# A change to a kernel

A Trainium2 kernel in Tile for eight cores. Each change is traced through the code before it is run; then its result is given, and at the end why.

## The inputs

From the reference program:

~~~python
D_MODEL = 4096
BATCH = 1
SEQ = 512
DEPTH = 1
N_MEM = 256
D_MIX = D_MODEL
HEAD_DIM = 128
ATT_WIDTH = D_MIX // 2
ATT_HEADS = ATT_WIDTH // HEAD_DIM
ATT_KV_HEADS = 4
KV_WIDTH = ATT_KV_HEADS * HEAD_DIM
WINDOW = 128
BLOCK = 128
ROPE_THETA = 500000.0
ROT_DIM = HEAD_DIM // 4
LRU_WIDTH = D_MIX // 4
LRU_BLOCKS = 8
LRU_BLOCK_DIM = LRU_WIDTH // LRU_BLOCKS
CONV_WIDTH = 4
CONV_PAD = (2, 1)
LRU_C = 8.0
MEM_HEADS = 4
MEM_WIDTH = D_MIX // 4
MEM_HEAD_DIM = MEM_WIDTH // MEM_HEADS
EPS = 1e-6
SPLIT_WIDTHS = [ATT_WIDTH, KV_WIDTH, KV_WIDTH, LRU_WIDTH, MEM_WIDTH, ATT_WIDTH, LRU_WIDTH, MEM_WIDTH]
IN_WIDTH = sum(SPLIT_WIDTHS)
kernel_name = "hymba_bidir_swa_rglru_memxattn"
_drawn_inputs = setup_float32
def setup_float32(seed: int = 0) -> dict:
    key = jax.random.key(0)
    ks = jax.random.split(key, 20)
    f32 = jnp.float32
    nrm = lambda k, shape, scale: jax.random.normal(k, shape, f32) * scale
    gain = lambda k, shape: 1.0 + 0.1 * jax.random.normal(k, shape, f32)
    u = jax.random.uniform(ks[11], (DEPTH, 2, LRU_WIDTH), f32, 0.9, 0.999)
    a0 = jnp.power(u, 1.0 / LRU_C)
    lam = jnp.log(a0) - jnp.log1p(-a0)
    return {
        "x": nrm(ks[0], (BATCH, SEQ, D_MODEL), 1.0),
        "mem": nrm(ks[1], (BATCH, N_MEM, D_MODEL), 1.0),
        "pre_norm_gain": gain(ks[2], (DEPTH, D_MODEL)),
        "w_in": nrm(ks[3], (DEPTH, D_MODEL, IN_WIDTH), D_MODEL ** -0.5),
        "att_sink": nrm(ks[4], (DEPTH, ATT_HEADS), 0.5),
        "conv_w": nrm(ks[5], (DEPTH, CONV_WIDTH, LRU_WIDTH), CONV_WIDTH ** -0.5),
        "conv_b": nrm(ks[6], (DEPTH, LRU_WIDTH), 0.02),
        "lru_w_a": nrm(ks[7], (DEPTH, 2, LRU_BLOCKS, LRU_BLOCK_DIM, LRU_BLOCK_DIM), LRU_BLOCK_DIM ** -0.5),
        "lru_b_a": nrm(ks[8], (DEPTH, 2, LRU_WIDTH), 0.02),
        "lru_w_x": nrm(ks[9], (DEPTH, 2, LRU_BLOCKS, LRU_BLOCK_DIM, LRU_BLOCK_DIM), LRU_BLOCK_DIM ** -0.5),
        "lru_b_x": nrm(ks[10], (DEPTH, 2, LRU_WIDTH), 0.02),
        "lru_lambda": lam,
        "mem_norm_gain": gain(ks[12], (DEPTH, D_MODEL)),
        "w_mem_kv": nrm(ks[13], (DEPTH, D_MODEL, 2 * MEM_WIDTH), D_MODEL ** -0.5),
        "att_out_gain": gain(ks[14], (DEPTH, ATT_WIDTH)),
        "lru_out_gain": gain(ks[15], (DEPTH, LRU_WIDTH)),
        "mem_out_gain": gain(ks[16], (DEPTH, MEM_WIDTH)),
        "w_out": nrm(ks[17], (DEPTH, D_MIX, D_MODEL), D_MIX ** -0.5),
        "post_norm_gain": gain(ks[18], (DEPTH, D_MODEL)),
    }
def setup_float32(seed=0):
    import zlib
    import numpy as np
    out = dict(_drawn_inputs(seed))
    spreads = {}
    factors = {'att_sink': 8.0, 'lru_b_a': 38.373, 'lru_b_x': 23.35}
    for name, (base, spread) in spreads.items():
        noise = np.random.default_rng([zlib.crc32(name.encode()), seed]).standard_normal(out[name].shape)
        drawn = base * np.exp(spread * noise) if base else spread * noise
        out[name] = __import__('jax').numpy.asarray(drawn.astype(out[name].dtype))
    for name, factor in factors.items():
        out[name] = (out[name] * factor).astype(out[name].dtype)
    return out
def setup_inputs():
    return {k: jnp.asarray(v).astype(jnp.bfloat16) for k, v in setup_float32(0).items()}
~~~

## The kernel

This version passes the check below.

~~~python
import numpy as np
from concourse import mybir, bass
from concourse.libnrt import PhysicalAddress, get_dma_mask_from_physical, logical_to_physical_core_id
AX = ("core_a", "core_b", "hbm")
ACT = mybir.ActivationFunctionType
OP = mybir.AluOpType
AXL = mybir.AxisListType
RING = 11
def input_shard_spec():
    return {
        "x": (None, None, AX),
        "mem": (None, None, AX),
        "pre_norm_gain": (None, AX),
        "mem_norm_gain": (None, AX),
        "att_sink": (None, AX),
        "conv_w": (None, None, AX),
        "conv_b": (None, AX),
        "lru_w_a": (None, None, AX, None, None),
        "lru_b_a": (None, None, AX),
        "lru_w_x": (None, None, AX, None, None),
        "lru_b_x": (None, None, AX),
        "lru_lambda": (None, None, AX),
        "att_out_gain": (None, AX),
        "lru_out_gain": (None, AX),
        "mem_out_gain": (None, AX),
        "w_out": (None, None, AX),
        "post_norm_gain": (None, AX),
    }
def _rope_tables():
    half = 16
    inv = np.power(np.float32(500000.0), -np.arange(half, dtype=np.float32) * 2.0 / 32)
    ang = np.arange(512, dtype=np.float32)[None, :] * inv[:, None]
    c, s = np.cos(ang), np.sin(ang)
    t = np.zeros((32, 2, 512), np.float32)
    t[:16, 0], t[16:, 0] = c, c
    t[:16, 1], t[16:, 1] = -s, s
    return t
def kernel(tc, ins, outs):
    nc = tc.nc
    bf = mybir.dt.bfloat16
    f32 = mybir.dt.float32
    out = outs[0]
    G8 = [list(range(8))]
    EPS = 1e-6
    pid = nc.partition_id()
    w_in, w_kv, w_out = ins["w_in"], ins["w_mem_kv"], ins["w_out"]
    V, S, P, T = nc.vector, nc.scalar, nc.gpsimd, nc.tensor
    rope_d = nc.inline_tensor(_rope_tables(), name="rope_tab")
    E = mybir.EngineType
    SYNC = mybir.DependencyInfo(mybir.DependencyClass.Sync, mybir.DependencyReason.DATA)
    chain = []
    def paced(ins, depth):
        if len(chain) >= depth:
            tc.add_manual_dep(ins.ins, chain[-depth].ins.name, SYNC, reason="paced loads")
        chain.append(ins)
        return ins
    with (tc.sbuf_pool(name="sb", bufs=1) as sb, tc.psum_pool(name="pa", bufs=5) as pa, tc.psum_pool(name="pm", bufs=3) as pm,
          tc.manual_schedule(engines={E.PE, E.DVE, E.Activation, E.Pool, E.SP})):
        def acc():
            return pa.tile([128, 512], f32, name="acc", tag="acc")
        def mis(shape, dt=f32):
            return pm.tile(shape, dt, name="mis", tag="mis")
        def b2(shape, name):
            return sb.tile(shape, bf, name=name, tag="b2", bufs=4)
        def k1(name):
            return sb.tile([128, 512], bf, name=name, tag="k1", bufs=4)
        def s4(shape, name):
            return sb.tile(shape, f32, name=name, tag="s4", bufs=5)
        def ring(shape, name):
            return sb.tile(shape, bf, name=name, tag="wring", bufs=RING)
        def wsrc(w, j, off, ncol):
            v = w[0, :, bass.ds(off, ncol)]
            return v.rearrange("(r j p) n -> j p r n", j=4, p=128)[j]
        def load256(w, name, j, off, depth=3):
            t = ring([128, 8, 256], f"{name}{j}")
            paced(nc.sync.dma_start(out=t[:], in_=wsrc(w, j, off, 256)), depth)
            return t
        def load128(tiles, name, j, off, depth=3):
            if j % 2 == 0:
                tiles.append(ring([128, 2, 8, 128], f"{name}{j}"))
            paced(nc.sync.dma_start(out=tiles[-1][:, j % 2], in_=wsrc(w_in, j, off, 128)), depth)
        warm = sb.tile([128, 512], bf, name="warm")
        V.memset(warm[:], 0.0)
        def warm_up(n):
            for _ in range(n):
                T.matmul(mis([128, 512])[:], warm[:, 0:128], warm[:], start=True, stop=True)
        warm_up(5)
        gv = sb.tile([4, 128], bf, name="gv")
        xs = sb.tile([128, 4, 512], bf, name="xs")
        xsrc = ins["x"][0].rearrange("(r p) n -> p r n", p=128)
        nc.sync.dma_start(out=xs[:, :, 0:256], in_=xsrc[:, :, 0:256])
        S.dma_start(out=gv[:], in_=ins["pre_norm_gain"][0].rearrange("(a n) -> a n", n=128))
        S.dma_start(out=xs[:, :, 256:512], in_=xsrc[:, :, 256:512])
        gm = sb.tile([128, 4], bf, name="gm")
        ms = b2([128, 2, 512], "ms")
        ident = sb.tile([128, 128], bf, name="ident")
        P.memset(ident[:], 0.0)
        P.affine_select(out=ident[:], in_=ident[:], compare_op=OP.not_equal, fill=1.0, base=0, pattern=[[-1, 128]], channel_multiplier=1)
        onesb = sb.tile([128, 1], bf, name="onesb")
        V.memset(onesb[:], 1.0)
        mhalf = sb.tile([128, 16], f32, name="mhalf")
        V.memset(mhalf[:], -0.5)
        warmed = sb.tile([128, 1], f32, name="warmed")
        ssx = sb.tile([128, 4], f32, name="ssx")
        ssm = sb.tile([128, 2], f32, name="ssm")
        xl = sb.tile([128, 516], f32, name="xl")
        V.memset(xl[:, 0:2], 0.0)
        V.memset(xl[:, 514:516], 0.0)
        wq, wza, wk, wx, wm = [], [], [], [], []
        wq.append(load256(w_in, "wq", 0, pid * 256))
        xTq = [sb.tile([128, 128], bf, name=f"xTq{r}") for r in range(4)]
        xTm = [None] + [k1(f"xTm{j}")[:] for j in range(1, 4)]
        memTm = b2([128, 4, 256], "memTm")
        vps = mis([128, 32], bf)
        T.transpose(vps[:, 0:4], gv[:], ident[0:4, 0:4])
        gT = sb.tile([128, 8], f32, name="gT")
        V.tensor_copy(gT[:, 0:4], vps[:, 0:4])
        for r in range(4):
            tp = mis([128, 128], bf)
            T.transpose(tp[:], xs[:, r, 0:128], ident[:])
            V.tensor_scalar(xTq[r][:], tp[:], gT[:, 0:1], None, OP.mult)
        for j in range(1, 4):
            tp = mis([128, 512], bf)
            for r in range(4):
                T.transpose(tp[:, r * 128:(r + 1) * 128], xs[:, r, j * 128:(j + 1) * 128], ident[:])
            V.tensor_scalar(xTm[j], tp[:], gT[:, j:j + 1], None, OP.mult)
        xT = [sb.tile([128, 8, 512], bf, name=f"xT{j}", tag="xT", bufs=4) for j in range(4)]
        memT = sb.tile([128, 8, 4, 256], bf, name="memT", tag="m16")
        ssall = sb.tile([128, 8, 4], f32, name="ssall")
        ssmall = sb.tile([128, 8, 2], f32, name="ssmall")
        kv = sb.tile([128, 2, 512], bf, name="kv")
        kq2 = sb.tile([128, 2, 512], bf, name="kq2")
        mkv2 = sb.tile([128, 2, 2, 256], bf, name="mkv2")
        c1 = tc.collective(replica_groups=G8, shared_outs=[t[:] for t in xT] + [ssall[:], ssmall[:], memT[:], kv[:], kq2[:], mkv2[:]], sems=14)
        cc = c1.__enter__()
        def bcast(k, dst, src, paced_depth=None):
            inc = cc.remote_dma_broadcast_einops(dst, src, remote_sem=cc.sems[k], repeat="R p f -> S p R f")
            trig = cc.last_trigger
            cc.wait_inc(cc.sems[k], inc, acquire=[dst])
            if paced_depth is not None:
                paced(trig, paced_depth)
        def bcast_parts(k, whole, parts, depth):
            inc = 0
            for a, (dst, src) in enumerate(parts):
                inc += cc.remote_dma_broadcast_einops(dst, src, remote_sem=cc.sems[k], repeat="R p f -> S p R f")
                paced(cc.last_trigger, depth + a)
            cc.wait_inc(cc.sems[k], inc, acquire=[whole])
        def at(arm, rank):
            phys = logical_to_physical_core_id(arm.logical - arm.logical % 8 + rank, arm.node_id_4) % 128
            return phys, PhysicalAddress.from_phys(phys, node_id=arm.node_id_4)
        def send(arm, rank, dst, src, sem):
            phys, to = at(arm, rank)
            mask = get_dma_mask_from_physical(int(arm) % 128, phys)
            cc.remote_dma(dst, src, remote_sem=sem, pid=to.pnc, routing_id=to.rid, dma_engine_mask=mask)
            return bin(mask).count("1")
        def pair_exchange(k, dst, src):
            for arm in tc.SwitchCoreId([E.Pool], n=128):
                me = arm.logical % 8
                got = sum(send(arm, r, dst[:, me % 2], src, cc.sems[k]) for r in (me ^ 1, me))
                assert got == 32, got
            cc.wait_inc(cc.sems[k], 32, acquire=[dst])
        for r in range(4):
            bcast((0, 10, 11, 12)[r], xT[0][:, :, r * 128:(r + 1) * 128], xTq[r][:], 99)
        wza.append(ring([128, 8, 256], "wza0"))
        for a in range(2):
            paced(nc.sync.dma_start(out=wza[0][:, 4 * a:4 * a + 4, :], in_=wsrc(w_in, 0, pid * 256 + 5120, 256)[:, 4 * a:4 * a + 4, :]), 3 + a)
        wq.append(load256(w_in, "wq", 1, pid * 256))
        for a in range(2):
            bcast((1, 13)[a], xT[1][:, :, a * 256:(a + 1) * 256], xTm[1][:, a * 256:(a + 1) * 256], 3 + a)
        wza.append(load256(w_in, "wza", 1, pid * 256 + 5120))
        wq.append(load256(w_in, "wq", 2, pid * 256))
        junk = sb.tile([128, 512], bf, name="junk")
        for r in range(4):
            S.activation(junk[:], xs[:, r, :], ACT.Square, accum_out=ssx[:, r:r + 1])
        bcast(4, ssall[:], ssx[:])
        def inv_rms(name, parts, count, n):
            t = sb.tile([128, n], f32, name=name)
            V.tensor_reduce(t[:], parts.rearrange("p r c -> p c r"), AXL.X, OP.add)
            V.tensor_scalar(t[:], t[:], 1.0 / count, EPS, OP.mult, OP.add)
            P.tensor_tensor(t[:], t[:], mhalf[:, 0:n], OP.pow)
            return t
        def to_columns(name, t, n):
            d = nc.dram_tensor(f"{name}_d", (n * 128,), f32, kind="Internal")
            S.dma_start(out=d[:].rearrange("(r p) -> p r", p=128), in_=t[:])
            c = sb.tile([128, n * 128], f32, name=name)
            S.dma_start(out=c[:], in_=d[:].rearrange("(a n) -> a n", a=1).to_broadcast([128, n * 128]))
            return c
        rbc = to_columns("rbc", inv_rms("rsx", ssall[:], 4096, 4), 4)
        bcast_parts(2, xT[2][:], [(xT[2][:, :, a * 256:(a + 1) * 256], xTm[2][:, a * 256:(a + 1) * 256]) for a in range(2)], 3)
        wza.append(load256(w_in, "wza", 2, pid * 256 + 5120))
        wq.append(load256(w_in, "wq", 3, pid * 256))
        bcast_parts(3, xT[3][:], [(xT[3][:, :, a * 256:(a + 1) * 256], xTm[3][:, a * 256:(a + 1) * 256]) for a in range(2)], 3)
        wza.append(load256(w_in, "wza", 3, pid * 256 + 5120))
        paced(nc.sync.dma_start(out=ms[:], in_=ins["mem"][0].rearrange("(r p) n -> p r n", p=128)), 3)
        for j in range(4):
            load128(wk, "wk", j, pid * 64 + (pid % 2) * 448 + 2048)
        for j in range(4):
            load128(wx, "wx", j, pid * 128 + 3072)
        def later(ins):
            tc.add_manual_dep(ins.ins, chain[15].ins.name, SYNC, reason="small loads behind the first broadcast")
        vec = sb.tile([128, 16], bf, name="vec")
        later(S.dma_start(out=gm[:], in_=ins["mem_norm_gain"][0].rearrange("(a n) -> n a", n=128)))
        rows = {}
        n = 0
        for key, cnt in (("conv_w", 4), ("conv_b", 1), ("lru_b_a", 2), ("lru_b_x", 2), ("lru_lambda", 2),
                         ("att_out_gain", 2), ("lru_out_gain", 1), ("mem_out_gain", 1)):
            rows[key] = n
            src = ins[key]
            src = src[0].rearrange("a n -> n a") if len(src.shape) == 3 else src[0].rearrange("(a n) -> n a", n=128)
            later(S.dma_start(out=vec[:, n:n + cnt], in_=src))
            n += cnt
        nvec = n
        rope = sb.tile([32, 2, 512], f32, name="rope")
        S.dma_start(out=rope[:], in_=rope_d[:])
        lw = sb.tile([128, 4, 128], bf, name="lw")
        S.dma_start(out=lw[:, 0:2, :], in_=ins["lru_w_a"][0, :, 0].rearrange("d i j -> i d j"))
        S.dma_start(out=lw[:, 2:4, :], in_=ins["lru_w_x"][0, :, 0].rearrange("d i j -> i d j"))
        sinkb = sb.tile([128, 2], bf, name="sinkb")
        S.dma_start(out=sinkb[:], in_=ins["att_sink"][0:1, :].to_broadcast([128, 2]))
        pgb = sb.tile([128, 512], bf, name="pgb")
        mask = sb.tile([128, 384], f32, name="mask")
        P.memset(mask[:], 0.0)
        P.affine_select(out=mask[:], in_=mask[:], compare_op=OP.is_ge, fill=-1e30, base=0, pattern=[[1, 384]], channel_multiplier=-1)
        P.affine_select(out=mask[:], in_=mask[:], compare_op=OP.is_ge, fill=-1e30, base=256, pattern=[[-1, 384]], channel_multiplier=1)
        ps = [acc() for _ in range(4)]
        def phase_a_z(j):
            for h in (range(8),) if j else (range(4), range(4, 8)):
                for i, R in [(i, R) for i in range(2) for R in h]:
                    T.matmul(ps[2 + i][:], wza[j][:, R, i * 128:(i + 1) * 128], xT[j][:, R, :], start=(j == 0 and R == 0), stop=(j == 3 and R == 7))
        def stream(lhs, src, dst, inserts=()):
            todo = dict(inserts)
            for n in range(32):
                if n in todo:
                    todo.pop(n)()
                j, R = divmod(n, 8)
                T.matmul(dst, lhs(j, R), src(j, R), start=(n == 0), stop=(n == 31))
            assert not todo, todo
        def xj(j, R):
            return xT[j][:, R, :]
        def stream_x(tiles, dst, inserts=()):
            stream(lambda j, R: tiles[j // 2][:, j % 2, R, :], xj, dst, inserts)
        def phase_a_cut(j, n, pieces=None):
            w = 512 // n
            for a in pieces or range(n):
                cs = slice(a * w, (a + 1) * w)
                for i in range(2):
                    for R in range(8):
                        T.matmul(ps[i][:, cs], wq[j][:, R, i * 128:(i + 1) * 128], xT[j][:, R, cs], start=(j == 0 and a == 0 and R == 0), stop=(j == 3 and a == n - 1 and R == 7))
        phase_a_cut(0, 4)
        phase_a_z(0)
        phase_a_cut(1, 2)
        phase_a_z(1)
        phase_a_cut(2, 2)
        phase_a_z(2)
        phase_a_cut(3, 2)
        V.tensor_copy(gT[:, 4:8], gm[:])
        for j2 in range(2):
            tp = mis([128, 2, 256], bf)
            for a in range(2):
                for r in range(2):
                    j = 2 * j2 + a
                    T.transpose(tp[:, a, r * 128:(r + 1) * 128], ms[:, r, j * 128:(j + 1) * 128], ident[:])
            for a in range(2):
                V.tensor_scalar(memTm[:, 2 * j2 + a, :], tp[:, a, :], gT[:, 4 + 2 * j2 + a:5 + 2 * j2 + a], None, OP.mult)
        for r in range(2):
            S.activation(junk[:], ms[:, r, :], ACT.Square, accum_out=ssm[:, r:r + 1])
        bcast(9, ssmall[:], ssm[:])
        rbm = to_columns("rbm", inv_rms("rsm", ssmall[:], 4096, 2), 2)
        qn = sb.tile([128, 2, 512], bf, name="qn")
        V.tensor_tensor(qn[:, 0, :], ps[0][:], rbc[:], OP.mult)
        V.tensor_tensor(qn[:, 1, :], ps[1][:], rbc[:], OP.mult)
        phase_a_z(3)
        def gate(z, dst, ysrc=None, hg=None):
            zz = s4([128, 2, 512], "zz")
            V.tensor_tensor(zz[:, 0, :], z, rbc[:], OP.mult)
            S.activation(zz[:, 1, :], zz[:, 0, :], ACT.Tanh, scale=0.5)
            if ysrc is None:
                V.scalar_tensor_tensor(dst, zz[:, 1, :], 1.0, zz[:, 0, :], OP.add, OP.mult)
            else:
                V.scalar_tensor_tensor(zz[:, 0, :], zz[:, 1, :], 1.0, zz[:, 0, :], OP.add, OP.mult)
                V.scalar_tensor_tensor(dst, ysrc, hg, zz[:, 0, :], OP.mult, OP.mult)
        shuf = [(i + 16) % 32 for i in range(32)]
        def do_rope(t):
            sh = sb.tile([32, 512], bf, name="rsh")
            a = sb.tile([32, 512], bf, name="rt1")
            V.stream_shuffle(sh[:], t[0:32, :], shuf)
            V.tensor_tensor(a[:], t[0:32, :], rope[:, 0, :], OP.mult)
            V.tensor_tensor(sh[:], sh[:], rope[:, 1, :], OP.mult)
            V.tensor_tensor(t[0:32, :], a[:], sh[:], OP.add)
        do_rope(qn[:, 0, :])
        do_rope(qn[:, 1, :])
        kvq = b2([128, 2, 512], "kvq")
        yga = b2([128, 2, 512], "yga")
        for h in range(2):
            gate(ps[2 + h][:], yga[:, h, :])
        vecT = sb.tile([128, 16], f32, name="vecT")
        V.tensor_copy(vecT[:, 0:nvec], vec[:, 0:nvec])
        kps = acc()
        stream_x(wk, kps[:])
        V.tensor_tensor(kvq[:, 0, :], kps[:], rbc[:], OP.mult)
        pair_exchange(5, kv[:], kvq[:, 0, :])
        def col(key, i=0):
            return vecT[:, rows[key] + i:rows[key] + i + 1]
        kT = kv[:, 0, :]
        lam = vecT[:, rows["lru_lambda"]:rows["lru_lambda"] + 2]
        sp = sb.tile([128, 8], f32, name="sp")
        V.tensor_scalar(sp[:, 0:2], lam, -1.0, None, OP.mult)
        V.tensor_tensor(sp[:, 2:4], lam, sp[:, 0:2], OP.min)
        S.activation(sp[:, 4:6], sp[:, 2:4], ACT.Exp)
        S.activation(sp[:, 6:8], sp[:, 4:6], ACT.Ln, bias=1.0)
        hvec = sb.tile([128, 16], f32, name="hvec")
        V.tensor_scalar(hvec[:, 0:nvec], vecT[:, 0:nvec], 0.5, None, OP.mult)
        def hcol(key, i=0):
            return hvec[:, rows[key] + i:rows[key] + i + 1]
        sinkf = sb.tile([128, 2], f32, name="sinkf")
        V.tensor_copy(sinkf[:], sinkb[:])
        for j in range(4):
            load128(wm, "wm", j, pid * 128 + 4096)
        wmk = []
        for j in range(4):
            if j == 0:
                bcast_parts(8, memT[:], [(memT[:, :, 2 * a:2 * a + 2, :].rearrange("p r j m -> p r (j m)"), memTm[:, 2 * a:2 * a + 2, :].rearrange("p j m -> p (j m)")) for a in range(2)], 3)
            wmk.append(load256(w_kv, "wmk", j, pid * 128 + (pid % 2) * 896))
        wzl = []
        for j in range(4):
            load128(wzl, "wzl", j, pid * 128 + 7168)
        wzm = []
        for j in range(4):
            load128(wzm, "wzm", j, pid * 128 + 8192)
        paced(nc.sync.dma_start(out=pgb[:], in_=ins["post_norm_gain"][0:1, :].to_broadcast([128, 512])), 3)
        pgh = sb.tile([128, 256], bf, name="pgh")
        xh = xs[:, 2:4, :].rearrange("p a (q n) -> p (a q) n", q=2)
        for h in range(2):
            ph, ch = slice(h * 64, h * 64 + 64), slice(h * 256, h * 256 + 256)
            later(S.dma_start(out=pgh[ph, :], in_=ins["post_norm_gain"][0:1, ch].to_broadcast([64, 256])))
            later(S.dma_start(out=xh[ph, :, :], in_=ins["x"][0, 256:512, ch].rearrange("(q p) n -> p q n", q=4)))
        wo = []
        for m in (4, 5, 0, 1, 2, 3, 6, 7):
            t = ring([128, 4, 512], f"wo{m}")
            src = w_out[0, m * 512:(m + 1) * 512, :].rearrange("(a p) n -> p a n", p=128)
            cuts = (0, 2, 4) if m in (0, 1, 5) else (0, 4)
            for lo, hi in zip(cuts, cuts[1:]):
                paced(nc.sync.dma_start(out=t[:, lo:hi, :], in_=src[:, lo:hi, :]), 3)
            wo.append((m, t))
        wo = dict(wo)
        vsb = sb.tile([128, 4, 128], bf, name="vsb")
        def v_transp():
            vp = mis([128, 512], bf)
            for kb in range(4):
                T.transpose(vp[:, kb * 128:(kb + 1) * 128], kv[:, 1, kb * 128:(kb + 1) * 128], ident[:])
            S.copy(vsb[:], vp[:].rearrange("p (a b) -> p a b", a=4))
        mx = sb.tile([128, 8], f32, name="mx")
        nmx = sb.tile([128, 8], f32, name="nmx")
        es = sb.tile([128, 8], f32, name="es")
        dn = sb.tile([128, 8], f32, name="dn")
        rd = sb.tile([128, 8], f32, name="rd")
        yatt = sb.tile([128, 2, 512], bf, name="yatt")
        sq = sb.tile([128, 4, 512], bf, name="sq")
        scale = 128.0 ** -0.5
        smx, pns, pts, yps = {}, {}, {}, {}
        def span(i):
            klo, khi = max(0, i - 1) * 128, min(4, i + 2) * 128
            return klo, khi, khi - klo
        def score(h, i):
            u = h * 4 + i
            klo, khi, nk = span(i)
            mo = 128 if i == 0 else 0
            sps = mis([128, 512])
            T.matmul(sps[:, 0:nk], qn[:, h, i * 128:(i + 1) * 128], kT[:, klo:khi], start=True, stop=True)
            s_ = sb.tile([128, 384], f32, name="s_", bufs=4)
            V.tensor_tensor_reduce(s_[:, 0:nk], sps[:, 0:nk], mask[:, mo:mo + nk], scale, sinkf[:, h:h + 1], OP.add, OP.max, mx[:, u:u + 1])
            V.tensor_scalar(nmx[:, u:u + 1], mx[:, u:u + 1], -1.0, None, OP.mult)
            S.activation(s_[:, 0:nk], s_[:, 0:nk], ACT.Exp, bias=nmx[:, u:u + 1], accum_out=dn[:, u:u + 1])
            smx[u] = s_
        def norm_p(h):
            hs = slice(h * 4, h * 4 + 4)
            S.activation(es[:, hs], nmx[:, hs], ACT.Exp, bias=sinkf[:, h:h + 1])
            V.tensor_tensor(dn[:, hs], dn[:, hs], es[:, hs], OP.add)
            V.reciprocal(rd[:, hs], dn[:, hs])
            for i in range(4):
                nk, u = span(i)[2], h * 4 + i
                pn = sb.tile([128, 384], bf, name="pn", bufs=4)
                V.tensor_scalar(pn[:, 0:nk], smx[u][:, 0:nk], rd[:, u:u + 1], None, OP.mult)
                pns[u] = pn
        def transp_p(h, i):
            nk, u = span(i)[2], h * 4 + i
            ptp = mis([128, 384], bf)
            for b in range(nk // 128):
                T.transpose(ptp[:, b * 128:(b + 1) * 128], pns[u][:, b * 128:(b + 1) * 128], ident[:])
            pt = sb.tile([128, 384], bf, name="pt", bufs=4)
            S.copy(pt[:, 0:nk], ptp[:, 0:nk])
            pts[u] = pt
        def pv(h, i):
            if i == 0:
                yps[h] = acc()
            klo, khi, nk = span(i)
            for b in range(nk // 128):
                T.matmul(yps[h][:, i * 128:(i + 1) * 128], vsb[:, klo // 128 + b, :], pts[h * 4 + i][:, b * 128:(b + 1) * 128], start=(b == 0), stop=(b == nk // 128 - 1))
            if i == 3:
                V.tensor_copy(yatt[:, h, :], yps[h][:])
        xps = acc()
        stream_x(wx, xps[:], {20: v_transp})
        do_rope(kT)
        V.tensor_tensor(xl[:, 2:514], xps[:], rbc[:], OP.mult)
        V.tensor_scalar(sp[:, 0:2], sp[:, 0:2], 0.0, None, OP.max)
        V.tensor_tensor(sp[:, 0:2], sp[:, 0:2], sp[:, 6:8], OP.add)
        Ap = sb.tile([128, 4], f32, name="Ap")
        V.tensor_scalar(Ap[:, 0:2], sp[:, 0:2], -4.0, None, OP.mult)
        V.tensor_scalar(Ap[:, 2:4], sp[:, 0:2], 4.0, None, OP.mult)
        xc = sb.tile([128, 512], f32, name="xc")
        xcb = sb.tile([128, 512], bf, name="xcb")
        def conv(i):
            if i == 0:
                V.tensor_scalar(xc[:], xl[:, 0:512], col("conv_w", 0), col("conv_b"), OP.mult, OP.add)
            else:
                V.scalar_tensor_tensor(xc[:], xl[:, i:i + 512], col("conv_w", i), xc[:], OP.mult, OP.add)
            if i == 3:
                V.tensor_copy(xcb[:], xc[:])
        tr = s4([128, 2, 512], "tr")
        ti = s4([128, 2, 512], "ti")
        la = s4([128, 2, 512], "la")
        lt = s4([128, 2, 512], "lt")
        def lru_gate(d, k):
            g = mis([128, 512])
            T.matmul(g[:], lw[:, 2 * k + d, :], xcb[:], start=True, stop=True)
            S.activation((ti if k else tr)[:, d, :], g[:], ACT.Tanh, scale=0.5, bias=hcol("lru_b_x" if k else "lru_b_a", d))
        def lru_exp(d):
            S.activation(la[:, d, :], tr[:, d, :], ACT.Exp, scale=Ap[:, d:d + 1], bias=Ap[:, d:d + 1])
            S.activation(lt[:, d, :], tr[:, d, :], ACT.Tanh, scale=Ap[:, 2 + d:3 + d], bias=Ap[:, 2 + d:3 + d])
        mps = acc()
        conv(0)
        conv(1)
        stream_x(wm, mps[:], {4: lambda: (score(0, 0), conv(2)), 10: lambda: (score(0, 1), conv(3)), 16: lambda: score(0, 2), 20: lambda: score(0, 3),
                              24: lambda: lru_gate(0, 0), 26: lambda: lru_gate(1, 0), 28: lambda: lru_gate(0, 1), 30: lambda: lru_gate(1, 1)})
        V.tensor_tensor(kvq[:, 1, :], mps[:], rbc[:], OP.mult)
        pair_exchange(6, kq2[:], kvq[:, 1, :])
        norm_p(0)
        lru_exp(0)
        mp = [acc(), acc()]
        mkv = b2([128, 2, 256], "mkv")
        def mem_proj(a, inserts):
            stream(lambda j, R: wmk[j][:, R, a * 128:(a + 1) * 128], lambda j, R: memT[:, R, j, :], mp[a][:, 0:256], inserts)
            V.tensor_tensor(mkv[:, a, :], mp[a][:, 0:256], rbm[:], OP.mult)
        def square(h):
            S.activation(sq[:, h, :], yatt[:, h, :], ACT.Square)
        def pv_head(h):
            for i in range(4):
                pv(h, i)
            V.scalar_tensor_tensor(yga[:, h, :], yatt[:, h, :], hcol("att_out_gain", h), yga[:, h, :], OP.mult, OP.mult)
        mem_proj(0, {6: lambda: score(1, 0), 10: lambda: score(1, 1), 14: lambda: score(1, 2), 18: lambda: score(1, 3),
                     22: lambda: transp_p(0, 0), 26: lambda: transp_p(0, 1), 29: lambda: transp_p(0, 2)})
        norm_p(1)
        for d in range(2):
            V.scalar_tensor_tensor(ti[:, d, :], ti[:, d, :], 1.0, xc[:], OP.add, OP.mult)
        def lru_decay():
            V.tensor_tensor(tr[:], la[:], la[:], OP.mult)
        mem_proj(1, {4: lambda: (transp_p(0, 3), lru_exp(1)), 14: lambda: (pv_head(0), lru_decay()), 20: lambda: transp_p(1, 0), 24: lambda: transp_p(1, 1), 27: lambda: transp_p(1, 2), 30: lambda: (transp_p(1, 3), square(0))})
        pair_exchange(7, mkv2[:], mkv[:])
        vsel = sb.tile([128, 256], bf, name="vsel")
        c1.__exit__(None, None, None)
        yLM = sb.tile([128, 2, 8, 512], bf, name="yLM", tag="m16")
        yL, yM = yLM[:, 0], yLM[:, 1]
        ssyall = sb.tile([128, 8, 18], f32, name="ssyall")
        yA = sb.tile([128, 2, 8, 512], bf, name="yA", tag="g16")
        c2 = tc.collective(replica_groups=G8, shared_outs=[yLM[:], yA[:], ssyall[:]], sems=5)
        cc = c2.__enter__()
        bcast(1, yA[:, 0], yga[:, 0, :])
        V.scalar_tensor_tensor(tr[:], tr[:], 1.0, lt[:], OP.add, OP.mult)
        S.activation(lt[:], tr[:], ACT.Sqrt, scale=0.25)
        S.activation(warmed[:], mhalf[:, 0:1], ACT.Exp)
        ylru = sb.tile([128, 512], bf, name="ylru")
        def scan(d):
            sl = slice(None, None, -1 if d else 1)
            V.tensor_tensor_scan(tr[:, d, sl], la[:, d, sl], ti[:, d, sl], 0.0, OP.mult, OP.add)
        def lru_out():
            V.tensor_tensor(ylru[:], tr[:, 0, :], tr[:, 1, :], OP.add)
            S.activation(sq[:, 2, :], ylru[:], ACT.Square)
        mmx = sb.tile([128, 4], f32, name="mmx")
        mdn = sb.tile([128, 4], f32, name="mdn")
        vm = sb.tile([128, 256], bf, name="vm")
        msb, mpn, mpt = {}, {}, {}
        def vm_transp():
            vmp = mis([128, 256], bf)
            for b in range(2):
                T.transpose(vmp[:, b * 128:(b + 1) * 128], vsel[:, b * 128:(b + 1) * 128], ident[:])
            S.copy(vm[:], vmp[:])
        def mscore(r):
            sps = mis([128, 512])
            for t in range(2):
                T.matmul(sps[:, 0:256], kq2[:, t, r * 128:(r + 1) * 128], mkv2[:, 0, t, :], start=(t == 0), stop=(t == 1))
            V.tensor_reduce(mmx[:, r:r + 1], sps[:, 0:256], AXL.X, OP.max)
            V.tensor_scalar(mmx[:, r:r + 1], mmx[:, r:r + 1], -1.0 / 16, None, OP.mult)
            s_ = sb.tile([128, 384], f32, name="s_", bufs=4)
            S.activation(s_[:, 0:256], sps[:, 0:256], ACT.Exp, scale=1.0 / 16, bias=mmx[:, r:r + 1], accum_out=mdn[:, r:r + 1])
            msb[r] = s_
        def mnorm():
            V.reciprocal(mdn[:], mdn[:])
            for r in range(4):
                pn = sb.tile([128, 384], bf, name="pn", bufs=4)
                V.tensor_scalar(pn[:, 0:256], msb[r][:, 0:256], mdn[:, r:r + 1], None, OP.mult)
                mpn[r] = pn
        def mtransp(r):
            ptp = mis([128, 384], bf)
            for b in range(2):
                T.transpose(ptp[:, b * 128:(b + 1) * 128], mpn[r][:, b * 128:(b + 1) * 128], ident[:])
            pt = sb.tile([128, 384], bf, name="pt", bufs=4)
            S.copy(pt[:, 0:256], ptp[:, 0:256])
            mpt[r] = pt
        ymem = sb.tile([128, 512], bf, name="ymem")
        def mem_pv():
            ymp = acc()
            for r in range(4):
                for b in range(2):
                    T.matmul(ymp[:, r * 128:(r + 1) * 128], vm[:, b * 128:(b + 1) * 128], mpt[r][:, b * 128:(b + 1) * 128], start=(b == 0), stop=(b == 1))
            V.tensor_copy(ymem[:], ymp[:])
            S.activation(sq[:, 3, :], ymem[:], ACT.Square)
        def last_score():
            mscore(3)
            mnorm()
        zps_l = acc()
        stream_x(wzl, zps_l[:], {6: lambda: (pv_head(1), V.tensor_tensor(ti[:], ti[:], lt[:], OP.mult), square(1),
                                            V.tensor_copy(vsel[:], mkv2[:, 1, bass.ds(pid % 2, 1), :]), scan(0)),
                                18: lambda: (vm_transp(), mscore(0)), 20: lambda: mscore(1), 22: lambda: mscore(2), 25: last_score})
        scan(1)
        bcast(2, yA[:, 1], yga[:, 1, :])
        ygl = k1("ygl")
        def lru_leaves():
            lru_out()
            gate(zps_l[:], ygl[:], ylru[:], hcol("lru_out_gain"))
            bcast(0, yL, ygl[:])
        zm = acc()
        ssy = sb.tile([128, 12], f32, name="ssy")
        UP, DOWN = slice(64, 128), slice(0, 64)
        def stats():
            stp = mis([128, 12])
            for r in range(4):
                rsl = slice(r * 128, (r + 1) * 128)
                for k, ts in enumerate(((0, 1), (2,), (3,))):
                    for t in ts:
                        T.matmul(stp[:, 3 * r + k:3 * r + k + 1], sq[:, t, rsl], onesb[:], start=(t == ts[0]), stop=(t == ts[-1]))
            V.tensor_copy(ssy[:], stp[:])
            inc = 0
            for dst, src in ((ssyall[:, :, 0:12], ssy[:]), (ssyall[UP, :, 12:18], ssy[DOWN, 6:12]), (ssyall[DOWN, :, 12:18], ssy[UP, 6:12])):
                inc += cc.remote_dma_broadcast_einops(dst, src, remote_sem=cc.sems[3], repeat="R p f -> S p R f")
            cc.wait_inc(cc.sems[3], inc, acquire=[ssyall[:]])
        stream_x(wzm, zm[:], {3: lambda: mtransp(0), 5: lambda: mtransp(1), 7: lambda: mtransp(2), 9: lambda: mtransp(3), 10: lru_leaves, 16: mem_pv, 27: stats})
        ygm = k1("ygm")
        gate(zm[:], ygm[:], ymem[:], hcol("mem_out_gain"))
        bcast(4, yM, ygm[:])
        epst = sb.tile([128, 1], f32, name="epst")
        V.memset(epst[:], EPS)
        spare = sb.tile([128, 1], f32, name="spare")
        S.activation(spare[:], epst[:], ACT.Sqrt)
        ry = sb.tile([128, 6, 3], f32, name="ry")
        V.tensor_reduce(ry[:].rearrange("p u k -> p (u k)"), ssyall[:].rearrange("p r c -> p c r"), AXL.X, OP.add)
        V.tensor_scalar(ry[:, :, 0:1], ry[:, :, 0:1], 1.0 / 2048, EPS, OP.mult, OP.add)
        V.tensor_scalar(ry[:, :, 1:3], ry[:, :, 1:3], 1.0 / 1024, EPS, OP.mult, OP.add)
        S.activation(ry[:], ry[:], ACT.Sqrt)
        V.reciprocal(ry[:], ry[:])
        ryh = sb.tile([128, 2, 2, 3], f32, name="ryh")
        for q in range(2):
            same, other = (DOWN, UP) if q == 0 else (UP, DOWN)
            P.tensor_copy(ryh[same, :, q, :], ry[same, 2:4, :])
            P.tensor_copy(ryh[other, :, q, :], ry[other, 4:6, :])
        c2.__exit__(None, None, None)
        ot = [s4([128, 2, 512], f"o{r}") for r in range(2)]
        o = [ot[0][:, 0, :], ot[0][:, 1, :]] + [ot[1][:, k // 2, (k % 2) * 256:(k % 2) * 256 + 256] for k in range(4)]
        resid = [xs[:, 0, :], xs[:, 1, :]] + [xh[:, k, :] for k in range(4)]
        rys = [ry[:, 0, :], ry[:, 1, :]] + [ryh[:, k // 2, k % 2, :] for k in range(4)]
        rows = [slice(0, 128), slice(128, 256)] + [slice(256 + 64 * k, 320 + 64 * k) for k in range(4)]
        gains = [pgb, pgb] + [pgh] * 4
        L, U = 5, range(6)
        LO, HI = slice(0, 128), slice(128, 256)
        ALL = [slice(0, 512)] * 2 + [slice(0, 256)] * 4
        oss = sb.tile([128, 6, 3], f32, name="oss")
        ossall = [sb.tile([128, 8, 6], f32, name=f"ossall{u}") for u in U]
        osum = sb.tile([128, 6], f32, name="osum")
        fa = [sb.tile([128, 8, 512], bf, name=f"fa{u}", tag="xT", bufs=4)[:] for u in range(2)]
        fb = [sb.tile([128, 2, 8, 256], bf, name=f"fb{u}", tag="xT", bufs=4) for u in range(2)]
        fa += [fb[k // 2][:, k % 2] for k in range(3)]
        fh, xf = fb[1][:, 1, 0:5, :], ring([128, 8, 256], "xf")
        fl = sb.tile([128, 3, 256], bf, name="fl")
        raw = range(1, 5)
        c3 = tc.collective(replica_groups=G8, shared_outs=fa[:2] + [t[:] for t in fb + ossall + [fl, xf]], sems=14)
        cc = c3.__enter__()
        S_F, S_X, S_RAW = 6, 12, 13
        def engines_into(arm, rank, senders):
            phys = at(arm, rank)[0]
            return sum(bin(get_dma_mask_from_physical(at(arm, k)[0], phys)).count("1") for k in senders)
        for arm in tc.SwitchCoreId([E.Pool], n=128):
            me = arm.logical % 8
            if me in raw:
                send(arm, 0, xf[:, me, :], resid[L], cc.sems[S_X])
            elif me == 0:
                cc.wait_inc(cc.sems[S_X], engines_into(arm, 0, raw), acquire=[xf[:, 1:5, :]])
        P.tensor_copy(xf[:, 0, :], resid[L])
        def project(a, n, y, w, u, cs, first, last):
            if u < 2:
                T.matmul(a[:, 0:n], y[:, rows[u]], w[:, cs], start=first, stop=last)
                return
            for h in range(2):
                T.matmul(a[h * 64:h * 64 + 64, 0:n], y[:, rows[u]], w[:, h * 256 + cs.start:h * 256 + cs.stop], start=first, stop=last)
        def into(u, cs, a, k, first):
            if first:
                S.activation(o[u][:, cs], a, ACT.Copy, scale=rys[u][:, k:k + 1])
            else:
                V.scalar_tensor_tensor(o[u][:, cs], a, rys[u][:, k:k + 1], o[u][:, cs], OP.mult, OP.add)
        def grp_l(u, first=True, cs=None):
            cs = cs or ALL[u]
            a, n = acc(), cs.stop - cs.start
            for R in range(8):
                project(a, n, yL[:, R, :], wo[4 + R // 4][:, R % 4, :], u, cs, R == 0, R == 7)
            into(u, cs, a[:, 0:n], 1, first)
        def grp_a(u, first=False, cs=None):
            cs = cs or ALL[u]
            a, n = acc(), cs.stop - cs.start
            for t in range(2):
                for R in range(8):
                    k = 2 * R + t
                    project(a, n, yA[:, t, R, :], wo[k // 4][:, k % 4, :], u, cs, R == 0 and t == 0, R == 7 and t == 1)
            into(u, cs, a[:, 0:n], 0, first)
        def grp_m(u, cuts, part=0, on_dve=None):
            for k, cs in enumerate(cuts):
                a, n = acc(), cs.stop - cs.start
                for R in range(8):
                    project(a, n, yM[:, R, :], wo[6 + R // 4][:, R % 4, :], u, cs, R == 0, R == 7)
                done = V.scalar_tensor_tensor(o[u][:, cs], a[:, 0:n], rys[u][:, 2:3], o[u][:, cs], OP.mult, OP.add)
                ss = oss[:, u, part + k:part + k + 1]
                if k == on_dve:
                    V.tensor_tensor_reduce(junk[:, cs], o[u][:, cs], o[u][:, cs], 1.0, 0.0, OP.mult, OP.add, ss)
                else:
                    S.activation(junk[:, cs], o[u][:, cs], ACT.Square, accum_out=ss)
            return done
        def drain(u, src, first, last, cs, queues, halves=(0, 1)):
            for h in (0,) if u < 2 else halves:
                p, off = (slice(0, 128), 0) if u < 2 else (slice(h * 64, h * 64 + 64), h * 256)
                d = out[0, rows[u], :].rearrange("p (r n) -> p r n", r=8)[:, first:last, off + cs.start:off + cs.stop]
                queues[h].dma_start(out=d, in_=src[p])
        def landed(sem, dst, senders=range(1, 8)):
            for arm in tc.SwitchCoreId([E.Pool], n=128):
                if arm.logical % 8 == 0:
                    cc.wait_inc(cc.sems[sem], engines_into(arm, 0, senders), acquire=[dst])
        def store(u, first=0, last=8, behind=False):
            eng, q = (E.Pool, nc.gpsimd) if behind else (E.SP, nc.sync)
            for arm in tc.SwitchCoreId([eng], n=128):
                if arm.logical % 8 == 0:
                    drain(u, fa[u][:, first:last, :], first, last, ALL[u], (q, q))
        def share(u, parts):
            mine = oss[:, u, 0:parts]
            moves = [(ossall[u][:, :, 0:parts], mine)]
            if u >= 2:
                moves += [(ossall[u][UP, :, parts:2 * parts], mine[DOWN]), (ossall[u][DOWN, :, parts:2 * parts], mine[UP])]
            inc = 0
            for arm in tc.SwitchCoreId([E.Pool], n=128):
                me = arm.logical % 8
                if me and pending:
                    v, f = pending[0]
                    send(arm, 0, fa[v][:, me, :], f, cc.sems[S_F + v])
                inc = 0
                for dst, src in moves:
                    inc += cc.remote_dma_broadcast_einops(dst, src, remote_sem=cc.sems[u], repeat="R p f -> S p R f")
                if me in raw and u == L:
                    send(arm, 0, fh[:, me, :], fh[:, 0, :], cc.sems[S_RAW])
            cc.wait_inc(cc.sems[u], inc, acquire=[ossall[u][:]])
            if pending:
                landed(S_F + pending[0][0], fa[pending[0][0]])
                pending.clear()
            if u < L:
                V.tensor_tensor(o[u], o[u], gains[u][:], OP.mult)
        def row_scale(u, parts):
            tot = osum[:, u:u + 1]
            V.tensor_reduce(tot, ossall[u][:, :, 0:parts if u < 2 else 2 * parts], AXL.XY, OP.add)
            S.activation(tot, tot, ACT.Sqrt, scale=1.0 / 4096, bias=epst[:])
            V.reciprocal(tot, tot)
            return tot
        pending = []
        def finish(u, tot):
            f = k1("f")[:, 0:ALL[u].stop]
            for arm in tc.SwitchCoreId([E.DVE], n=128):
                V.scalar_tensor_tensor(f if arm.logical % 8 else fa[u][:, 0, :], o[u], tot, resid[u], OP.mult, OP.add)
            pending.append((u, f))
        res = sb.tile([128, 5, 256], bf, name="res")
        half = [slice(0, 256), slice(256, 512)]
        grp_a(0, True)
        grp_l(0, False)
        grp_l(1)
        grp_m(0, half)
        share(0, 2)
        finish(0, row_scale(0, 2))
        grp_a(1)
        grp_m(1, half)
        share(1, 2)
        store(0, behind=True)
        for u in range(2, L):
            grp_l(u)
            finish(u - 1, row_scale(u - 1, 2))
            grp_a(u)
            grp_m(u, [LO, HI])
            share(u, 2)
            if u == 2:
                store(1, 0, 4)
            else:
                if u == 3:
                    store(1, 4, 8, True)
                store(u - 1)
        grp_l(L)
        finish(L - 1, row_scale(L - 1, 2))
        grp_a(L)
        grp_m(L, [slice(0, 128), slice(128, 192), slice(192, 256)], 0, 2)
        og, f = fh[:, 0, :], k1("f")[:, 0:256]
        V.tensor_tensor(og, o[L], pgh[:], OP.mult)
        share(L, 3)
        store(L - 1)
        landed(S_RAW, fh[:, 1:5, :], raw)
        tot = row_scale(L, 3)
        for arm in tc.SwitchCoreId([E.Pool, E.SP, E.DVE, E.Activation], n=128):
            me = arm.logical % 8
            if me > 4:
                V.scalar_tensor_tensor(f, og, tot, resid[L], OP.mult, OP.add)
                send(arm, 0, fl[:, me - 5, :], f, cc.sems[S_F + L])
            elif me == 0:
                S.activation(fh[:, 3:5, :], fh[:, 3:5, :], ACT.Copy, scale=tot)
                V.tensor_scalar(fh[:, 0:2, :], fh[:, 0:2, :], tot, None, OP.mult)
                V.tensor_scalar(fh[:, 2, :], fh[:, 2, :], tot, None, OP.mult)
                V.tensor_tensor(res[:, 0:2, :], fh[:, 0:2, :], xf[:, 0:2, :], OP.add)
                V.tensor_tensor(res[:, 2:5, :], fh[:, 2:5, :], xf[:, 2:5, :], OP.add)
                cc.wait_inc(cc.sems[S_F + L], engines_into(arm, 0, range(5, 8)), acquire=[fl[:]])
                drain(L, res[:, 0:2, :], 0, 2, ALL[L], (nc.sync, nc.gpsimd))
                drain(L, res[:, 2:5, :], 2, 5, ALL[L], (nc.sync, nc.gpsimd))
                drain(L, fl, 5, 8, ALL[L], (nc.sync, nc.gpsimd))
        c3.__exit__(None, None, None)
~~~

## The check

Each version is built for the chip and then run in the instruction-level simulator with its race detector on. The run must end, and the outputs must be finite and agree with the reference within bounds. A version can fail by a data race, a semaphore race, a deadlock, NaN or inf, wrong values, a read of memory that it has not written, or a refusal by the build. The simulator fills memory that was never written with NaN and refuses most reads of bytes that still belong to an earlier tile. Tile gives a tile its slot at its first write; tiles of one tag take their slots in the order in which the code first writes them, while other ready work may be reordered; a deadlock over slots is found when the kernel is built.

## Change 1, to the kernel above

~~~diff
--- before.py
+++ after.py
@@ -712,6 +712,7 @@
         share(L, 3)
         store(L - 1)
         landed(S_RAW, fh[:, 1:5, :], raw)
+        V.tensor_copy(spare[:], xf[:, 0, 0:1])
         tot = row_scale(L, 3)
         for arm in tc.SwitchCoreId([E.Pool, E.SP, E.DVE, E.Activation], n=128):
             me = arm.logical % 8
@@ -726,6 +727,7 @@
                 V.tensor_tensor(res[:, 2:5, :], fh[:, 2:5, :], xf[:, 2:5, :], OP.add)
                 cc.wait_inc(cc.sems[S_F + L], engines_into(arm, 0, range(5, 8)), acquire=[fl[:]])
                 drain(L, res[:, 0:2, :], 0, 2, ALL[L], (nc.sync, nc.gpsimd))
+                drain(L, fl, 5, 8, ALL[L], (S, None), (0,))
                 drain(L, res[:, 2:5, :], 2, 5, ALL[L], (nc.sync, nc.gpsimd))
-                drain(L, fl, 5, 8, ALL[L], (nc.sync, nc.gpsimd))
+                drain(L, fl, 5, 8, ALL[L], (None, nc.sync), (1,))
         c3.__exit__(None, None, None)
~~~

### Trace

1. The hunks, in order.
 - Hunk 1 adds `V.tensor_copy(spare[:], xf[:, 0, 0:1])` after `landed(S_RAW, ...)` and before `row_scale(L, 3)`. It reads one bf16 column of `xf` (tag `wring`) on VectorE and writes `spare`, [128, 1] f32.
 - Hunk 2, in the `me == 0` arm, replaces one drain of `fl` over `(nc.sync, nc.gpsimd)` by two: half 0 on `S` (ScalarE queue), placed before the `res[:, 2:5]` drain, and half 1 on `nc.sync`, placed after it.

2. Operands of the new copy. `xf` is `ring([128, 8, 256], "xf")`, so `xf[:, 0, 0:1]` is [128, 1] bf16 and `spare` is [128, 1] f32, both SBUF. VectorE computes in fp32 internally, and a bf16 to f32 copy is a cast. Legal.

3. Who writes `xf[:, 0, :]`? `P.tensor_copy(xf[:, 0, :], resid[L])` runs on every core, outside any arm, just after the S_X switch. `resid[L]` is `xh[:, 3, :]`, 128 partitions by 256, loaded in two halves by the `later(S.dma_start(...))` lines. So column 0 is written on all 128 partitions of all eight cores, under the same name, before the read in program order. The Pool to DVE dependency is a tile access that Tile tracks.

4. Could the read touch bytes a remote core is still writing? Remote sends go to `xf[:, me, :]` for `me in raw`, that is 1 to 4, on rank 0. Slot 0 is bytes 0 to 511 of each partition; slots 1 to 4 start at 512. The copy reads bytes 0 and 1 only. Disjoint, and rank 0 also waits `cc.sems[S_X]` with `acquire=[xf[:, 1:5, :]]` beforehand. No overlap.

5. `spare` already has a writer: `S.activation(spare[:], epst[:], ACT.Sqrt)`. The new write is a write after write across ACT and DVE, on a bufs=1 tile still allocated under its single call. Tile tracks WAW, and nothing reads `spare`. No race.

6. Does the copy alter the wait order? DVE order at the end is `V.tensor_tensor(og...)`, then the new copy, then `V.tensor_reduce(tot...)`. The copy waits only for Pool's copy into `xf[:, 0]`, early in c3. That Pool copy follows the S_X wait on rank 0, met by ranks 1 to 4 sending residuals, which need no DVE result from the tail. So no cycle. It also makes DVE observe Pool's `xf` write before the arm, where `V.tensor_tensor(res[:, 0:2, :], ..., xf[:, 0:2, :])` needs it.

7. Arguments of the new drains. `drain(u, src, first, last, cs, queues, halves=(0, 1))`: with u = 5 the loop is `halves if u >= 2`. Call one: halves `(0,)`, queues `(S, None)`, index 0 is `S`. Call two: halves `(1,)`, queues `(None, nc.sync)`, index 1 is `nc.sync`. `None` is never dereferenced. The parameter precedes this change in `drain`'s signature.

8. Coverage. `rows[5]` is 448 to 511. For h = 0: p = 0:64, output columns off 0 to 255 of rank blocks 5 to 7; for h = 1: p = 64:128, off 256 to 511. Source `fl[p]` is [64, 3, 256], destination [64, 3, 256]. Together both halves are stored once each. The `res` drains cover blocks 0:2 and 2:5. The eight blocks are complete, without overlap among destinations.

9. Does ACT belong to the switch? `tc.SwitchCoreId([E.Pool, E.SP, E.DVE, E.Activation], n=128)` includes Activation, and the arm already has `S.activation(fh[:, 3:5, :], ...)`. So a DMA issued from `S` in that arm is on a listed engine. The Trainium skill's DMA page says plain DMAs from SP and ACT are HWDGE, and bf16 to bf16 needs no cast (`out` was already stored from SP), so `S` is legal.

10. Is `fl` ordered before the ACT read? `cc.wait_inc(cc.sems[S_F + L], ..., acquire=[fl[:]])` precedes both drains; sem 11 counts the engines of ranks 5 to 7. The acquire declares the write of `fl`, as it did when SP read it in the previous version; a consumer on ACT depends on it through the tile. Does ACT need Pool within the arm? Tile makes that wait by semaphore from Pool to ACT. Whether an arm supports Pool to ACT waits: DVE `fh` and ACT `fh` already feed `V.tensor_tensor(res[:, 2:5, :])` across engines inside it. Closes.

11. Deadlock: ACT has nothing after its `fh` activation except the DMA. Its wait on Pool depends on ranks 5 to 7, whose sends need `tot`, from the already shared sums. The `res[:, 2:5]` result needs ACT's activation, which is issued first in ACT order. No cycle. Moving half 1 to SP after `res[:, 2:5]` half 0 puts SP's wait on DVE before `fl`; also no cycle.

12. Kernel end: the ACT DMA's completion is tracked as Tile's other DMAs are, and the tail drain follows. `fl` is not reused.

13. Forecast: a pass. The riskiest access is ACT's read of `fl`, closed by `cc.wait_inc(..., acquire=[fl[:]])` in the same arm; next is the DVE read of `xf[:, 0]`, closed by `P.tensor_copy(xf[:, 0, :], resid[L])`.

Verdict before the run: it passes the check (chance of passing: 86 in 100).

### Result

The version passed the check.

## Why change 1 passed

A near version read memory that it had not written, or went out of bounds:

~~~text
concourse.bass_interp.WorkerFailure: Worker process crashed during simulation: 2 (exit code 1), 3 (exit code 1), 4 (exit code 1), 5 (exit code 1), 6 (exit code 1), 7 (exit code 1), 8 (exit code 1)
Worker 2 raised RuntimeError: Attempt to read data for sbuf tensor xf_2005 (id: 178) accessed memory that's potentially conflicting with
- wzl2_891 (line 70, id: 80)
(The other workers' errors are in this exception's `raised`, and on stderr.)
~~~

From that version to this one:

~~~diff
--- before.py
+++ after.py
@@ -713,5 +713,5 @@
         store(L - 1)
         landed(S_RAW, fh[:, 1:5, :], raw)
-        V.tensor_copy(spare[:], xf[:, 4, 0:1])
+        V.tensor_copy(spare[:], xf[:, 0, 0:1])
         tot = row_scale(L, 3)
         for arm in tc.SwitchCoreId([E.Pool, E.SP, E.DVE, E.Activation], n=128):
~~~

The added `V.tensor_copy(spare[:], xf[:, 0, 0:1])` stands outside any arm, so all eight cores run it. `xf` takes its bytes from the `wring` tag, whose slots held weights earlier, so a read is safe only where this core's `xf` has been written. Slot 0 is written on every core by `P.tensor_copy(xf[:, 0, :], resid[L])`, also outside any arm; that line keeps the read right.

Slots 1 to 4 are filled only on the core with `me == 0`, by `send(arm, 0, xf[:, me, :], resid[L], cc.sems[S_X])` from ranks 1 to 4. The near version read `xf[:, 4, 0:1]` everywhere. Its message names workers 2 to 8, the seven other than the first, and worker 2's read of `xf` met bytes of `wzl2`, a ring tile from the same tag. The rule, a refusal of bytes that still belong to an earlier tile, comes from the check and the message.

The moved `fl` drains hold because `cc.wait_inc(cc.sems[S_F + L], ..., acquire=[fl[:]])` makes this core's later reads of `fl`, on whichever queue, wait for the announced count.

On a chip. No chip run of this version is shown, and a pass in the simulator leaves that open.

The trace in hindsight. The forecast was right. Step 3 decided it: slot 0 is written on all eight cores, outside any arm, on all 128 partitions. Step 4 adds that sends touch only slots 1 to 4 on rank 0, from byte 512 on.

Step 10 asks "Does ACT need Pool within the arm? Tile makes that wait by semaphore from Pool to ACT." False: by default `wait_inc` executes nothing and holds no engine; the later reads of `fl` themselves wait for the count. Step 4's "rank 0 also waits `cc.sems[S_X]`" and step 6's "follows the S_X wait on rank 0" share the error: the acquire covers `xf[:, 1:5, :]`, so neither the Pool copy into slot 0 nor this read is held. Step 11's "Its wait on Pool" falls likewise. The pass settles the doubt on the ScalarE drain.

To carry over. When an added read stands outside the core arms, check for each core who wrote exactly that slice: a buffer filled by remote sends to one rank stays unwritten on the others, and a reused ring slot then still holds an earlier tile.
